# A change to a kernel

A Trainium2 kernel in Tile. Each change is traced through the code before it is run; then its result is given, and at the end why.

## The inputs

From the reference program:

~~~python
D_MODEL = 2048
BATCH = 1
SEQ = 256
DEPTH = 1
D_MIX = D_MODEL
D_LRU = D_MIX // 2
D_RET = D_MIX - D_LRU
LRU_BLOCKS = 8
LRU_BLOCK_W = D_LRU // LRU_BLOCKS
CONV_W = 4
LRU_C = 8.0
RET_HEADS = 8
RET_HD = D_RET // RET_HEADS
CHUNK = 128
ROPE_BASE = 10000.0
D_FF = ((8 * D_MODEL + 3 * 256 - 1) // (3 * 256)) * 256
EPS = 1e-6
SPLITS = (D_LRU, 2 * D_LRU, 2 * D_LRU + D_RET, 2 * D_LRU + 2 * D_RET, 2 * D_LRU + 3 * D_RET)
D_IN = 2 * D_LRU + 4 * D_RET
kernel_name = "hymba_rglru_retention_hybrid"
_drawn_inputs = setup_inputs
def setup_inputs(seed: int = 0) -> dict:
    key = jax.random.key(seed)
    ks = jax.random.split(key, 20)
    f32 = jnp.float32
    def nrm(k, shape, scale):
        return jax.random.normal(k, shape, f32) * scale
    u = jax.random.uniform(ks[8], (DEPTH, D_LRU), f32, 0.9, 0.999)
    s = u ** (1.0 / LRU_C)
    lru_lambda = jnp.log(s) - jnp.log1p(-s)
    return {
        "x": nrm(ks[0], (BATCH, SEQ, D_MODEL), 1.0),
        "ln1_w": 1.0 + nrm(ks[1], (DEPTH, D_MODEL), 0.02),
        "w_in": nrm(ks[2], (DEPTH, D_MODEL, D_IN), D_MODEL ** -0.5),
        "conv_w": nrm(ks[3], (DEPTH, CONV_W, D_LRU), CONV_W ** -0.5),
        "conv_b": nrm(ks[4], (DEPTH, D_LRU), 0.01),
        "gate_a_w": nrm(ks[5], (DEPTH, LRU_BLOCKS, LRU_BLOCK_W, LRU_BLOCK_W), LRU_BLOCK_W ** -0.5),
        "gate_a_b": nrm(ks[6], (DEPTH, D_LRU), 0.01),
        "gate_x_w": nrm(ks[7], (DEPTH, LRU_BLOCKS, LRU_BLOCK_W, LRU_BLOCK_W), LRU_BLOCK_W ** -0.5),
        "gate_x_b": nrm(ks[9], (DEPTH, D_LRU), 0.01),
        "lru_lambda": lru_lambda,
        "ret_gn_w": 1.0 + nrm(ks[10], (DEPTH, D_RET), 0.02),
        "w_out": nrm(ks[11], (DEPTH, D_MIX, D_MODEL), D_MIX ** -0.5),
        "ln2_w": 1.0 + nrm(ks[12], (DEPTH, D_MODEL), 0.02),
        "w_ffn_gate": nrm(ks[13], (DEPTH, D_MODEL, D_FF), D_MODEL ** -0.5),
        "w_ffn_up": nrm(ks[14], (DEPTH, D_MODEL, D_FF), D_MODEL ** -0.5),
        "w_ffn_down": nrm(ks[15], (DEPTH, D_FF, D_MODEL), D_FF ** -0.5),
        "final_norm_w": 1.0 + nrm(ks[16], (D_MODEL,), 0.02),
    }
def setup_inputs(seed=0):
    import zlib
    import numpy as np
    out = dict(_drawn_inputs(seed))
    spreads = {}
    factors = {'ln1_w': 2.929,
     'conv_b': 9.048,
     'gate_a_b': 64.0,
     'gate_x_b': 64.0,
     'ret_gn_w': 6.952,
     'ln2_w': 4.275,
     'final_norm_w': 8.456}
    for name, (base, spread) in spreads.items():
        noise = np.random.default_rng([zlib.crc32(name.encode()), seed]).standard_normal(out[name].shape)
        drawn = base * np.exp(spread * noise) if base else spread * noise
        out[name] = __import__('jax').numpy.asarray(drawn.astype(out[name].dtype))
    for name, factor in factors.items():
        out[name] = (out[name] * factor).astype(out[name].dtype)
    return out
~~~

## The kernel

This version passes the check below. Parts that the changes do not touch are left out, as marked.

~~~python
import math
from contextlib import ExitStack
import concourse.bass as bass
import concourse.tile as tile
from concourse import mybir
from concourse._compat import with_exitstack
F32 = mybir.dt.float32
F32R = mybir.dt.float32r
AF = mybir.ActivationFunctionType
ALU = mybir.AluOpType
PSUM = bass.MemoryType.PSUM
P = 128
D = 2048
S = 256
KT = D // P
DFF = 5632
FT = DFF // P
NLRU = 8
NH = 8
EPS = 1e-6
# ... lines 21 to 37 stand in the diff
    epool = early.enter_context(tc.tile_pool(name="conv", bufs=2))
    tpool = early.enter_context(tc.tile_pool(name="tmp", bufs=8))
    late = []
    pmm = ctx.enter_context(tc.tile_pool(name="pmm", bufs=4, space=PSUM))
    paux = ctx.enter_context(tc.tile_pool(name="paux", bufs=4, space=PSUM))
    counter = [0]
    def nm(s):
        counter[0] += 1
        return f"{s}_{counter[0]}"
    def act_tile(name, dt=F32):
        return apool.tile([P, 512], dt, tag="act", name=nm(name))
    def res_tile(name, dt=F32):
        return xpool.tile([P, 512], dt, tag="xh", name=nm(name))
    def late_tile(name, dt=F32):
        return late[0].tile([P, 512], dt, tag="late", name=nm(name))
    def tmp(name):
        return tpool.tile([P, S], F32, tag="tmp", name=nm(name))
    def bank(name):
        return pmm.tile([P, 512], F32, tag="mm", name=nm(name))
    def aux(name):
        return paux.tile([P, 512], F32, tag="aux", name=nm(name))
    xt = []
    for i in range(KT // 2):
        xt.append(xpool.tile([P, 512], F32, tag="xh", name=f"x_{i}"))
    small = cpool.tile([P, N_SMALL], F32, name="small")
    def xs(k):
        return xt[k // 2][:, (k % 2) * S : (k % 2) * S + S]
    ident = cpool.tile([P, P], F32, name="ident")
    ones = cpool.tile([P, P], F32, name="ones")
# ... lines 67 to 72 left out
    for _ in range(9):
        pe.matmul(ps_warm[:, :P], ones, ones, start=True, stop=True)
    def col(c):
        return small[:, c : c + 1]
    def split(dst_h, dst_l, src):
        act.copy(out=dst_h, in_=src)
        v.tensor_tensor(out=dst_l, in0=src, in1=dst_h.bitcast(F32), op=ALU.subtract)
    class Unit:
        n_loads = 2
        def __init__(self, src, pieces=1, before=None, after=None):
            self.src, self.pieces, self.before, self.after = src, pieces, before, after
            self.h, self.l = [], []
        def load(self, j):
            raw = rpool.tile([P, 1024], F32, tag="raw", name=nm("raw"))
            h = wpool.tile([P, 1024], F32R, tag="wh", name=nm("wh"))
# ... lines 88 to 101 left out
        def part(self, k, w, c0, cw):
# ... lines 103 to 106 left out
    program = []
    def mm_fm(ps, wh, wl, hl, first, last):
        pe.matmul(ps, wh, hl, start=first, stop=False)
# ... lines 110 to 120 left out
        pe.matmul(ps, ah, wh, start=first, stop=False)
        pe.matmul(ps, ah, wl, start=False, stop=False)
        pe.matmul(ps, al, wh, start=False, stop=last)
    def halves(ps, dst):
        act.copy(out=dst, in_=ps[:, S : 2 * S])
        v.tensor_tensor(out=dst, in0=ps[:, :S], in1=dst, op=ALU.add)
    def fm_tile(unit, acts, order, post, one=False, room=bank):
        def run():
            ps = room("fm")
            for n, k in enumerate(order):
                if n == 8 and halfway:
                    halfway.pop()()
                wh, wl = unit.part(k, P, 0, P)
                if one:
                    mm_fm1(ps[:, :S], wh, wl, acts[k], n == 0, n == len(order) - 1)
                else:
                    mm_fm(ps, wh, wl, acts[k], n == 0, n == len(order) - 1)
            post(ps)
        program.append(([unit], run))
    def tm_block(units, acts, post, together=1, split=()):
        pieces = [(0, 0, 512)] + [(1, c0, cw) for c0, cw in split or [(0, 512)]]
        ps = {}
        def mm(unit, i, k, piece):
            t, c0, cw = piece
            wh, wl = unit.part(k, 512, c0, cw)
            first, last = i == 0 and k == 0, i == len(units) - 1 and k == 3
            mm_tm(ps[piece][:, c0 : c0 + cw], acts(4 * i + k), t, wh, wl, first, last)
        def chunk(first, group):
            def run():
                if first == 0:
                    for piece in pieces:
                        ps[piece] = bank("tm")
                its = [(unit, first + n, k) for n, unit in enumerate(group) for k in range(4)]
                if first + len(group) < len(units):
                    for it in its:
                        for piece in pieces:
                            mm(*it, piece)
                    return
                for piece in pieces:
                    for it in its:
                        mm(*it, piece)
                    t, c0, cw = piece
                    post(t, ps[piece], c0, cw)
# ... lines 164 to 180 left out
    def rsqrt_small(dst, var, scale, n):
        t0 = cpool.tile([P, n], F32, name=nm("rs0"))
        t1 = cpool.tile([P, n], F32, name=nm("rs1"))
        act.activation(out=t1, in_=var, func=AF.Sqrt, scale=scale, bias=eps_t)
        v.tensor_scalar(out=t0, in0=var, scalar1=scale, scalar2=EPS, op0=ALU.mult, op1=ALU.add)
        v.reciprocal(out=t1, in_=t1)
        v.tensor_tensor(out=t0, in0=t0, in1=t1, op=ALU.mult)
        v.tensor_tensor(out=t0, in0=t0, in1=t1, op=ALU.mult)
        v.tensor_scalar(out=t0, in0=t0, scalar1=-0.5, scalar2=1.5, op0=ALU.mult, op1=ALU.add)
        v.tensor_tensor(out=dst, in0=t0, in1=t1, op=ALU.mult)
    def rms_scale(sumsq, r_tok, r_bc, then=None):
        ps = aux("rms")
# ... lines 193 to 209 left out
    r2_tok = cpool.tile([P, 2], F32, name="r2_tok")
    sumsq = cpool.tile([P, 512], F32, name="sumsq")
    u = [None] * KT
    def make_u(k):
        hl = act_tile("u", F32R)
# ... lines 215 to 220 left out
    def squares():
        for i in range(KT // 2):
            sq = act_tile("sq") if i else sumsq
# ... lines 224 to 233 left out
    hs = [None] * 4
    def pair(lst, n, name):
        if lst[n // 2] is None:
            lst[n // 2] = act_tile(name)
        return lst[n // 2][:, (n % 2) * S : (n % 2) * S + S]
# ... lines 239 to 253 left out
        for _ in range(3):
# ... lines 255 to 280 left out
    def lru_gate(n):
        c = pair(xc, n, "xc")
        ps = aux("gate")
# ... lines 284 to 287 left out
        act.activation(out=r, in_=ps[:, :S], func=AF.Sigmoid, bias=col(C_BA + n))
        act.activation(out=i, in_=ps[:, S:], func=AF.Sigmoid, bias=col(C_BX + n))
        t = pair(tt, n, "tt")
        act.activation(out=t, in_=r, func=AF.Tanh, scale=c2[:, n : n + 1])
        v.tensor_scalar(out=t, in0=t, scalar1=TINY, scalar2=None, op0=ALU.max)
        pool.tensor_tensor(out=pair(iu, n, "iu"), in0=i, in1=c, op=ALU.mult)
    root = [None] * 4
    def lru_roots():
        for i in range(4):
            root[i] = act_tile("root")
            act.activation(out=root[i], in_=tt[i], func=AF.Sqrt)
    def lru_scan(n):
        t, s = pair(tt, n, "tt"), pair(root, n, "root")
        p, a, b = tmp("p"), tmp("a"), tmp("b")
        v.scalar_tensor_tensor(out=p, in0=t, scalar=1.0, in1=s, op0=ALU.add, op1=ALU.mult)
        v.reciprocal(out=p, in_=p)
        v.scalar_tensor_tensor(out=a, in0=t, scalar=1.0, in1=s, op0=ALU.subtract, op1=ALU.mult)
        v.scalar_tensor_tensor(out=a, in0=a, scalar=-1.0, in1=p, op0=ALU.mult, op1=ALU.mult)
        act.activation(out=b, in_=s, func=AF.Square)
        v.tensor_tensor(out=b, in0=b, in1=t, op=ALU.add)
# ... lines 308 to 314 stand in the diff
        v.tensor_tensor(out=g, in0=g, in1=r1, op=ALU.mult)
        act.activation(out=q, in_=g, func=AF.Square, scale=math.sqrt(0.044715))
# ... lines 317 to 326 stand in the diff
    decay = [None] * NH
    qk = {}
    vv = [None] * 4
    sg = [None] * 4
    oo = [None] * 4
    def load_ret():
        for h in range(NH):
            decay[h] = act_tile("decay")
            pool.dma_start(out=decay[h][:, :384], in_=A["decay"][h])
# ... lines 336 to 339 left out
    def qk_half(which, j, e, ps):
        t = tmp("qk")
        halves(ps, t)
        half[(which, j, e)] = t
        if e == 1:
            a, b = half.pop((which, j, 0)), t
            o = act_tile("rope")
# ... lines 347 to 351 left out
            for g in range(2):
                rows, cs = slice(64 * g, 64 * g + 64), slice(S * g, S * g + S)
# ... lines 354 to 365 left out
    def head(h):
        cs = slice(S * (h % 2), S * (h % 2) + S)
        q, k = qk[("q", h // 2)][:, cs], qk[("k", h // 2)][:, cs]
        ps = aux("sc")
# ... lines 370 to 373 left out
        def pv():
# ... lines 375 to 380 left out
            for t in range(2):
# ... lines 382 to 384 left out
                st = epool.tile([P, 6], F32, tag="st", name=nm("st"))
                v.bn_stats(out=st, in_=oo[2 * t + c][:, o : o + P])
                v.bn_aggr(out=mv[:, 8 * c + 4 * t + h % 4, :], in_=st)
        defer(1, pv)
    mv = cpool.tile([P, 16, 2], F32, name="mv")
    gr = cpool.tile([P, 16], F32, name="gr")
    gnh = cpool.tile([P, NH], F32, name="gnh")
    gm = cpool.tile([P, 16], F32, name="gm")
    def group_norm(c):
        ns = slice(8 * c, 8 * c + 8)
        rsqrt_small(gr[:, ns], mv[:, ns, 1], 1.0, 8)
        v.scalar_tensor_tensor(out=gm[:, ns], in0=mv[:, ns, 0], scalar=-1.0, in1=gr[:, ns], op0=ALU.mult, op1=ALU.mult)
        for t in range(2):
            o = oo[2 * t + c]
            for h in range(4):
                n = 8 * c + 4 * t + h
                oh = o[:, h * P : h * P + P]
                act.activation(out=oh, in_=oh, func=AF.Identity, scale=gr[:, n : n + 1], bias=gm[:, n : n + 1])
            v.tensor_tensor(out=o, in0=o, in1=sg[2 * t + c], op=ALU.mult)
        if c == 0:
            v.tensor_scalar(out=gnh, in0=small[:, C_GN : C_GN + NH], scalar1=0.5, scalar2=None, op0=ALU.mult)
    def ret_y(h):
        ps = aux("yt")
# ... lines 408 to 422 stand in the diff
            self.h, self.l = [act_tile("ah", F32R)], [act_tile("al", F32R)]
            split(self.h[0], self.l[0], f)
            if sums:
                a11, a21, a12, a22 = (f[:, n * P : n * P + P] for n in range(4))
                g = act_tile("s")
                s1, s2, s3, s4 = (g[:, n * P : n * P + P] for n in range(4))
                v.tensor_tensor(out=s1, in0=a22, in1=a21, op=ALU.subtract)
                v.tensor_tensor(out=s2, in0=a11, in1=s1, op=ALU.add)
                v.tensor_tensor(out=s3, in0=a11, in1=a21, op=ALU.subtract)
                v.tensor_tensor(out=s4, in0=a12, in1=s2, op=ALU.subtract)
                self.h.append(tile("sh", F32R))
                self.l.append(tile("sl", F32R))
                split(self.h[1], self.l[1], g)
        def __getitem__(self, which):
# ... lines 437 to 472 stand in the diff
        n_loads = 2
        def __init__(self, src, sums, before=None):
            self.src, self.sums, self.before = src, sums, before
            self.parts = {}
            self.apart = False
        def cut(self, names, raw):
            if self.apart:
                for n, name in enumerate(names):
                    self.parts[name] = act_tile("bh", F32R), act_tile("bl", F32R)
                    split(*self.parts[name], raw[:, n * 512 : n * 512 + 512])
                return
            h, l = (wpool.tile([P, 1024], F32R, tag=g, name=nm(g)) for g in ("wh", "wl"))
            split(h, l, raw)
            for n, name in enumerate(names):
                self.parts[name] = h[:, n * 512 : n * 512 + 512], l[:, n * 512 : n * 512 + 512]
        def load(self, half):
            r = rpool.tile([P, 1024], F32, tag="raw", name=nm("raw"))
            nc.sync.dma_start(out=r, in_=self.src[:, half * 1024 : half * 1024 + 1024])
            if half == 0 and self.before:
                self.before()
            if not self.sums:
# ... lines 494 to 501 left out
            self.add(r)
            self.cut(("t1", "t3"), self.ra)
            self.cut(("t2", "t4"), r)
        def add(self, r):
            b11, b12, b22, b21 = self.ra[:, :512], self.ra[:, 512:], r[:, :512], r[:, 512:]
            for dst, a, b in ((b11, b11, b12), (b12, b12, b22), (b22, b11, b22), (b21, b22, b21)):
                v.tensor_tensor(out=dst, in0=a, in1=b, op=ALU.add)
    EIGHT = (
        ("c11", "a11", "b11"), ("c12", "a11", "b12"), ("c22", "a21", "b12"), ("c21", "a21", "b11"),
        ("c11", "a12", "b21"), ("c12", "a12", "b22"), ("c22", "a22", "b22"), ("c21", "a22", "b21"),
    )
    LAST = tuple(e for c in ("c11", "c21", "c12", "c22") for e in EIGHT if e[0] == c)
    SEVEN = (
        ("p1", "a11", "b11"), ("c11", "a12", "b21"), ("c12", "s4", "b22"),
        ("p5", "s1", "t1"), ("p6", "s2", "t2"), ("p7", "s3", "t3"), ("c21", "a22", "t4"),
    )
    def room(m):
        return (aux, bank)[m % 2]
    def three(p, left, right, first, last, onto=False):
        (ah, al), (bh, bl) = left, right
# ... lines 522 to 528 stand in the diff
            todo += [(i, *e, 0, 512) for e in (SEVEN if q.sums else EIGHT if i < len(quads) - 1 else LAST)]
        for c, c0, cw, *some in tail:
            four = [(n, c, a, b, c0, cw, i) for i in range(n, len(quads)) for o, a, b in EIGHT if o == c[:3]]
            todo += four[some[0] if some else slice(None)]
        firsts, lasts = {}, {}
        for m, (_, c, *_) in enumerate(todo):
            firsts.setdefault(c, m)
            lasts[c] = m
        closed = {c: max([firsts[c]] + [m for m, e in enumerate(todo) if e[:2] < (n,) and e[1] == c]) for c in early}
        at = [0]
        def step(i):
            def run():
                while at[0] < len(todo) and todo[at[0]][0] == i:
                    m, (_, c, a, b, c0, cw, *q) = at[0], todo[at[0]]
                    if firsts[c] == m:
                        ps[c] = room(index + (c[0] == "p" or len(c) > 3))(c)
                    q = q[0] if q else i
                    right = tuple(t[:, c0 : c0 + cw] for t in quads[q].parts[b])
                    p, shut = ps[c][:, c0 : c0 + cw], closed.get(c, len(todo))
                    three(p, lefts[q][a], right, firsts[c] == m, m in (lasts[c], shut), m > shut)
                    if shut == m:
                        early[c]()
# ... lines 551 to 562 stand in the diff
                    step(n)()
            program.append((quads[n:], end))
    class Shared(Quad):
        hl = None, None
        def load(self, half):
            r = rpool.tile([P, 1024], F32, tag="raw", name=nm("raw"))
            nc.sync.dma_start(out=r, in_=self.src[:, half * 1024 : half * 1024 + 1024])
            h, l = self.hl
            if half == 0:
                self.ra = r
                h, l = self.hl = [wpool.tile([P, 1024], F32R, tag=g, name=nm(g)) for g in ("wh", "wl")]
                self.parts["b11"] = h[:, :512], l[:, :512]
                split(*self.parts["b11"], r[:, :512])
                return
            self.add(r)
            self.parts["t2"] = h[:, 512:], l[:, 512:]
            split(*self.parts["t2"], r[:, :512])
            self.cut(("t1", "t3"), self.ra)
            self.parts["t4"] = act_tile("t4h", F32R), act_tile("t4l", F32R)
            split(*self.parts["t4"], r[:, 512:])
    class Direct(Quad):
        n_loads = 1
        def __init__(self, shared):
            super().__init__(shared.src, True)
            self.shared = shared
        def load(self, half):
            r = rpool.tile([P, 1024], F32, tag="raw", name=nm("raw"))
# ... lines 590 to 610 stand in the diff
            v.tensor_tensor(out=p, in0=ps["c12"], in1=p1, op=ALU.subtract)
            v.tensor_tensor(out=q, in0=p, in1=ps["c22"], op=ALU.subtract)
# ... lines 613 to 677 stand in the diff
                for t, g in enumerate(gated):
                    o = c * S + t * P
# ... lines 680 to 706 stand in the diff
                    else:
                        defer(2, lambda b=b: turn(b))
        return post
    fw = [None] * 4
    def load_fw():
        for c in range(4):
            fw[c] = late_tile("fw")
            nc.sync.dma_start(out=fw[c], in_=A["final_norm_w"][c * 512 : c * 512 + 512].partition_broadcast(P))
    ssq = cpool.tile([P, 2, 5], F32, name="ssq")
    pre = cpool.tile([P, 2], F32, name="pre")
    m3 = cpool.tile([P, 2], F32, name="m3")
    r3 = cpool.tile([P, 2], F32, name="r3")
    rw3 = cpool.tile([P, 2], F32, name="rw3")
    dl = [None] * (FT // 2)
    def down_block(d):
        ps = {}
        def make(p):
            dl[p] = Left(ff[p], p in SUMMED_DOWN, res_tile if p == SUMMED_DOWN[-1] else act_tile)
        def tile_of(c):
            return 2 * d + int(c[2]) - 1, int(c[1]) - 1
        def into(c, a, b=None, op=ALU.add):
            h = htok[tile_of(c)]
            t = a
            if b is not None:
                t = act_tile("part")
                v.tensor_tensor(out=t, in0=a, in1=b, op=ALU.subtract)
            v.tensor_tensor(out=h, in0=h, in1=t, op=op)
            return t
        def post(c):
            if c == "p1":
                ps["a1"] = act_tile("part")
                act.copy(out=ps["a1"], in_=ps[c])
                into("c11", ps["a1"])
            elif c == "p7":
                n = act_tile("n")
                v.tensor_tensor(out=n, in0=ps["p6"], in1=ps["a1"], op=ALU.subtract)
                into("c12", n, ps["p5"])
                m = into("c21", n, ps["p7"], ALU.subtract)
                into("c22", m, ps["p5"])
            elif c[0] == "c":
                cb, t = tile_of(c)
                if d and c[:3] == "c22":
                    c0 = S * (c == "c22b")
                    down_post(cb, t, c0, S, ps[c][:, c0 : c0 + S])
                else:
                    h = htok[cb, t]
                    v.tensor_tensor(out=h, in0=ps[c], in1=h, op=ALU.add)
                    down_post(cb, t, 0, 512)
        n = FT // 2
        quads = [
            Quad(A["w_down"][d * n + i], i in SUMMED_DOWN, (lambda i=i: make(i)) if d == 0 else None) for i in range(n)
        ]
        if d:
            quads[-1].apart = quads[-2].apart = True
        tail = [("c11", 0, 512), ("c12", 0, 512), ("c21", 0, 512)]
        def half_over():
            h = htok[3, 1][:, S:]
            act.copy(out=h, in_=ps["c22"][:, S:])
            v.tensor_tensor(out=ps["c22b"][:, S:], in0=ps["c22b"][:, S:], in1=h, op=ALU.add)
        early = {}
        if d:
            early["c22"] = lambda: v.tensor_tensor(out=ps["c22"], in0=ps["c22"], in1=htok[3, 1], op=ALU.add)
            early["c22b"] = half_over
            tail[:0] = [("c22b", S, S, slice(0, 1))]
# ... lines 771 to 777 stand in the diff
        f = fw[cb][:, c0 : c0 + cw]
        n = cb + (c0 > 0)
        j = act_tile("junk")
        act.activation(out=j[:, :cw], in_=src, func=AF.Square, accum_out=ssq[:, t, n : n + 1])
        p = pre[:, t : t + 1]
        if cb < 3:
            pool.tensor_tensor(out=h, in0=h, in1=f, op=ALU.mult)
            if cb == 2:
                if t == 0:
                    act.activation(out=warm, in_=ssq[:, t, n : n + 1], func=AF.Sqrt)
                v.tensor_reduce(out=p, in_=ssq[:, t, :3], axis=mybir.AxisListType.X, op=ALU.add)
                v.tensor_scalar(out=p, in0=p, scalar1=1.0 / D, scalar2=EPS, op0=ALU.mult, op1=ALU.add)
            return
        if c0 + cw < 512:
            v.tensor_scalar(out=p, in0=ssq[:, t, n : n + 1], scalar1=1.0 / D, scalar2=p, op0=ALU.mult, op1=ALU.add)
            v.tensor_tensor(out=h, in0=src, in1=f, op=ALU.mult)
            return
        q, r, w = ssq[:, t, n : n + 1], r3[:, t : t + 1], m3[:, t : t + 1]
        act.activation(out=r, in_=q, func=AF.Sqrt, scale=1.0 / D, bias=p)
        v.tensor_scalar(out=w, in0=q, scalar1=1.0 / D, scalar2=p, op0=ALU.mult, op1=ALU.add)
        v.tensor_tensor(out=h, in0=src, in1=f, op=ALU.mult)
# ... lines 799 to 827 left out
        act.copy(out=vv[2 * t], in_=ps)
# ... lines 829 to 841 left out
    for n in range(NLRU):
        def post(ps, n=n):
            defer(max(1, 4 - n), lambda: lru_in(n, ps))
            defer(max(9, 12 - n), lambda: lru_gate(n))
            if n == NLRU - 1:
                defer(10, lru_roots)
                for m in range(NLRU):
                    defer((12, 15, 18, 20, 22, 24, 26, 28)[m], lambda m=m: lru_scan(m))
        fm_tile(Unit(A["w_lx"][n]), u, range(KT), post, room=aux if n in (2, 3, 6, 7) else bank)
    first = [True]
    for which in ("k", "q"):
        for j in range(4):
            for e in range(2):
                def post(ps, which=which, j=j, e=e):
                    if first[0]:
                        rope_tables()
                        first[0] = False
                    if (which, j, e) == ("q", 1, 0):
                        load_ret()
                    qk_half(which, j, e, ps)
                fm_tile(Unit(A["w_" + which][2 * j + e]), u, range(KT), post)
    tm_block([Unit(A["w_v"][4 + i]) for i in range(4)], lambda k: u[k], lambda t, ps, c0, cw: v_out(1, t, ps))
    for c in range(2):
        def post(t, ps, c0, cw, c=c):
            rg_out(c, t, ps)
            if t == 1:
                defer(2, lambda: group_norm(c))
                for h in range(4):
                    defer(4 + h // 2, lambda h=h: ret_y(4 * c + h))
        tm_block([Unit(A["w_rg"][4 * c + i]) for i in range(4)], lambda k: u[k], post)
# ... lines 872 to 887 stand in the diff
    loads = [(un, j) for units, _ in program for un in units for j in range(un.n_loads)]
    done, need = 0, 0
    for step, (units, run) in enumerate(program):
        need += sum(un.n_loads for un in units)
        while done < min(len(loads), need + AHEAD):
            un, j = loads[done]
            un.load(j)
            done += 1
        if head_at <= step < head_at + NH:
            head(step - head_at)
        run()
# ... lines 899 to 901 left out
def _fm(w, np):
    k, n = w.shape
    return w.reshape(k // P, P, n // P, P).transpose(2, 1, 0, 3).reshape(n // P, P, k)
def _tm(w, np):
# ... lines 906 to 908 left out
def _sides(w):
    k, n = w.shape
    a = w.reshape(k, n // 1024, 2, 512)
    return (a[:, :, e].reshape(k, n // 2) for e in range(2))
def _quads(left, right, np):
    k, n = left.shape
    a, b = (w.reshape(k // 256, 2, P, n // 512, 512).transpose(3, 0, 1, 2, 4) for w in (left, right))
    q = np.stack([a[:, :, 0], b[:, :, 0], b[:, :, 1], a[:, :, 1]], axis=3)
    return q.reshape(n // 512 * (k // 256), P, 2048)
# ... lines 918 to 924 left out
def kernel(**inputs):
# ... lines 926 to 928 left out
    f32 = np.float32
    g = {k: np.asarray(a) for k, a in inputs.items()}
    w_in = g["w_in"][0]
    seg = [w_in[:, i * 1024 : i * 1024 + 1024] for i in range(6)]
    rope = _rope_order(np)
    def cols(a):
        return a.reshape(-1, P).T
    arrays = {
        "x": g["x"][0].T.reshape(KT // 2, 2, P, S).transpose(0, 2, 1, 3).reshape(KT // 2, P, 512),
        "small": np.concatenate(
# ... lines 939 to 941 left out
            ],
            axis=1,
        ),
        "gates": np.stack([g["gate_a_w"][0], g["gate_x_w"][0]], axis=1)
        .reshape(4, 2, 2, P, P).transpose(0, 3, 1, 2, 4).reshape(4, P, 512),
        "w_lx": _fm(seg[0], np),
        "w_lg": _fm(seg[1], np),
        "w_q": _fm(seg[2][:, rope], np),
# ... lines 950 to 956 stand in the diff
    }
    pos = np.arange(S, dtype=f32)
    inv = (f32(10000.0) ** (-np.arange(0, P, 2, dtype=f32) / f32(P))).astype(f32)
    ang = (pos[:, None] * inv[None, :]).astype(f32)
    trig = np.concatenate([np.cos(ang).T, np.sin(ang).T], axis=1).astype(f32)
    arrays["trig"] = np.concatenate([trig, trig], axis=0)
    lg = np.log1p(-np.exp2(-5.0 - np.arange(NH, dtype=np.float64)))
    i, j = np.arange(S)[None, :], np.arange(P)[:, None]
    dec = np.where(i >= j, np.exp(lg[:, None, None] * np.maximum(i - j, 0)), 0.0) * P**-0.5
    arrays["decay"] = np.concatenate([dec, dec[:, :, :P]], axis=2).astype(f32)
    arrays["ident"] = np.eye(P, dtype=f32)
    nc = bacc.Bacc("TRN2", target_bir_lowering=False, num_devices=1)
    feed, aps = {}, {}
    for name, a in arrays.items():
        a = np.ascontiguousarray(a)
        feed[f"in_{name}"] = a
        aps[name] = nc.dram_tensor(f"in_{name}", a.shape, mybir.dt.from_np(a.dtype), kind="ExternalInput").ap()
    out = nc.dram_tensor("out", (S, D), F32, kind="ExternalOutput").ap()
# ... lines 975 to 977 left out
    return r.results[0]["out"].reshape(1, S, D)
~~~

## The check

Each version is built for the chip and then run in the instruction-level simulator with its race detector on. The run must end, and the outputs must be finite and agree with the reference within bounds. A version can fail by a data race, a semaphore race, a deadlock, NaN or inf, wrong values, a read of memory that it has not written, or a refusal by the build. The simulator fills memory that was never written with NaN and refuses most reads of bytes that still belong to an earlier tile. Tile gives a tile its slot at its first write; tiles of one tag take their slots in the order in which the code first writes them, while other ready work may be reordered; a deadlock over slots is found when the kernel is built. The race detector takes semaphore waits and drains, with what follows from them, as order. Queue order serves between TensorE's matmuls and transposes, except in the row-tile case below; on another engine it does not order a compute instruction's write after an earlier compute instruction's read, whatever the distance. It also counts as data races, when nothing orders them, two engines on one PSUM bank and 32-partition quadrant, reads included; two matmuls from different row tiles of one tiling mode into one bank and quadrant; and two Pool instructions in which different Q7 cores both read or both write the same 16 partitions, the cores being counted from each operand's start partition. A wait on an engine's compute instruction covers its earlier compute instructions. Most reads of SBUF or PSUM bytes last written under another tensor's name are refused, padding included.

## Change 1, to the kernel above

~~~diff
--- before.py
+++ after.py
@@ -21,17 +21,18 @@
 TINY = 1e-30
 C_LN1, C_LN2, C_CW, C_CB, C_BA, C_BX, C_LAM, C_GN = 0, 16, 32, 64, 72, 80, 88, 96
 N_SMALL = 104
-SUMMED = (2, 3, 4)
-SUMMED_MORE = (1, 2, 3, 4)
-SUMMED_FIRST = (2,)
+SUMMED = ((), (4, 5, 6), (2, 3)) + ((1, 2, 3), (0, 1, 2, 3)) * 4 + ((1, 2, 3), (1, 2, 3))
+SUMMED_OUT, SUMMED_FFN = (4, 5, 6), (0, 1, 2, 3)
+PLAIN = ((4, 5, 6, 7, 0, 1, 2, 3),) * 2 + (tuple(range(8)),) * 11
+STEPS = ("ppsppsppspp", "pdpsdpsdpp", "pdpsdpspspp") + ("pspsdpsdpsdp", "psdpsdpsddp") * 4 + ("psdpsdpsdpp", "pdpdpdpp")
 SUMMED_DOWN = (2, 5, 8, 11, 14, 17)
 @with_exitstack
 def tile_hymba_layer(ctx: ExitStack, tc: tile.TileContext, A: dict, out: bass.AP):
     nc = tc.nc
     v, act, pool, pe = nc.vector, nc.scalar, nc.gpsimd, nc.tensor
     cpool = ctx.enter_context(tc.tile_pool(name="consts", bufs=1))
-    apool = ctx.enter_context(tc.tile_pool(name="acts", bufs=59))
-    xpool = ctx.enter_context(tc.tile_pool(name="resid", bufs=10))
+    apool = ctx.enter_context(tc.tile_pool(name="acts", bufs=61))
+    xpool = ctx.enter_context(tc.tile_pool(name="resid", bufs=8))
     rpool = ctx.enter_context(tc.tile_pool(name="raw", bufs=5))
     wpool = ctx.enter_context(tc.tile_pool(name="split", bufs=4))
     early = ctx.enter_context(ExitStack())
@@ -308,7 +309,14 @@
         v.tensor_tensor(out=b, in0=b, in1=p, op=ALU.mult)
         v.tensor_tensor(out=b, in0=b, in1=pair(iu, n, "iu"), op=ALU.mult)
         v.tensor_tensor_scan(out=pair(hs, n, "hs"), data0=a, data1=b, initial=0.0, op0=ALU.mult, op1=ALU.add)
-    y = [None] * KT
+    y, yf = [None] * (KT // 2), [None] * (KT // 2)
+    def y_half(k):
+        if k % 2 == 0:
+            yf[k // 2] = act_tile("yf")
+        return yf[k // 2][:, (k % 2) * S : (k % 2) * S + S]
+    def y_done(k):
+        if k % 2:
+            y[k // 2] = Left(yf[k // 2], k // 2 in SUMMED_OUT)
     def lru_out(n, ps):
         g, q = tmp("g"), tmp("q")
         halves(ps, g)
@@ -317,10 +325,13 @@
         v.scalar_tensor_tensor(out=q, in0=q, scalar=1.0, in1=g, op0=ALU.add, op1=ALU.mult)
         act.activation(out=q, in_=q, func=AF.Tanh, scale=math.sqrt(2.0 / math.pi))
         v.scalar_tensor_tensor(out=g, in0=q, scalar=1.0, in1=g, op0=ALU.add, op1=ALU.mult)
-        v.scalar_tensor_tensor(out=g, in0=g, scalar=0.5, in1=pair(hs, n, "hs"), op0=ALU.mult, op1=ALU.mult)
-        hl = act_tile("y", F32R)
-        split(hl[:, :S], hl[:, S:], g)
-        y[n] = hl
+        v.scalar_tensor_tensor(
+            out=y_half(n), in0=g, scalar=0.5, in1=pair(hs, n, "hs"), op0=ALU.mult, op1=ALU.mult
+        )
+        y_done(n)
+        cb, t = divmod(n, 2)
+        htok[cb, t] = res_tile("htok")
+        nc.sync.dma_start(out=htok[cb, t], in_=A["x_tok"][t * P : t * P + P, cb * 512 : cb * 512 + 512])
     trig = [None]
     cr = cpool.tile([P, S], F32, name="cr")
     sr = cpool.tile([P, S], F32, name="sr")
@@ -408,15 +419,10 @@
         for t in range(2):
             o = oo[2 * t + h // 4][:, (h % 4) * P : (h % 4) * P + P]
             pe.transpose(ps[:, t * P : t * P + P], o, ident)
-        hl = act_tile("y", F32R)
-        g = gnh[:, h : h + 1]
-        act.activation(out=hl[:, :S], in_=ps[:, :S], func=AF.Copy, scale=g)
-        v.scalar_tensor_tensor(
-            out=hl[:, S:], in0=ps[:, :S], scalar=g, in1=hl[:, :S].bitcast(F32), op0=ALU.mult, op1=ALU.subtract
-        )
-        y[NLRU + h] = hl
+        act.activation(out=y_half(NLRU + h), in_=ps[:, :S], func=AF.Copy, scale=gnh[:, h : h + 1])
+        y_done(NLRU + h)
     hh = [None] * (KT // 2)
-    hf = [None]
+    htok = {}
     class Left:
         names = ("a11", "a21", "a12", "a22", "s1", "s2", "s3", "s4")
         def __init__(self, f, sums, tile=act_tile):
@@ -437,36 +443,31 @@
             n = self.names.index(which)
             o = n % 4 * P
             return self.h[n // 4][:, o : o + P], self.l[n // 4][:, o : o + P]
-    def out_post(f, ps):
-        x = xs(f)
-        if f < KT - 2:
-            t = act_tile("op")[:, :S]
-            halves(ps, t)
-            v.tensor_tensor(out=x, in0=x, in1=t, op=ALU.add)
-        else:
-            v.tensor_tensor(out=x, in0=ps[:, :S], in1=x, op=ALU.add)
-        if f % 2 == 0:
-            hf[0] = act_tile("hf")
-        act.activation(out=hf[0][:, (f % 2) * S : (f % 2) * S + S], in_=x, func=AF.Copy, scale=col(C_LN2 + f))
-        if f % 2:
-            hh[f // 2] = Left(hf[0], f // 2 in SUMMED_MORE)
-        sq = sumsq[:, :S] if f == 0 else act_tile("sq")[:, :S]
-        act.activation(out=sq, in_=x, func=AF.Square)
-        if f:
-            v.tensor_tensor(out=sumsq[:, :S], in0=sumsq[:, :S], in1=sq, op=ALU.add)
-    def norm2():
-        ps = room(1)("rms")
-        for t in range(2):
-            pe.matmul(ps[:, 2 * t : 2 * t + 2], sumsq[:, t * P : t * P + P], ones[:, 0:2], start=True, stop=True)
-        rsqrt_small(r2_tok, ps[:, 0:4:2], 1.0 / D, 2)
-    htok = {}
-    def resid_tok(cb, room):
-        for t in range(2):
-            ps = room("ht")
-            for i in range(4):
-                pe.transpose(ps[:, i * P : i * P + P], xs(4 * cb + i)[:, t * P : t * P + P], ident)
-            htok[(cb, t)] = xpool.tile([P, 512], F32, tag="xh", name=nm("htok"))
-            act.copy(out=htok[(cb, t)], in_=ps)
+    sq2 = cpool.tile([P, 2, 4], F32, name="sq2")
+    v2 = cpool.tile([P, 2], F32, name="v2")
+    turns = []
+    def out_post(d):
+        def turn(p):
+            pt, f = room(d)("ht"), act_tile("hf")
+            for c in range(2):
+                for t in range(2):
+                    h = htok[p // 2, t][:, (p % 2) * S + c * P : (p % 2) * S + c * P + P]
+                    pe.transpose(pt[:, c * S + t * P : c * S + t * P + P], h, ident)
+            for c in range(2):
+                cs = slice(c * S, c * S + S)
+                act.activation(out=f[:, cs], in_=pt[:, cs], func=AF.Copy, scale=col(C_LN2 + 2 * p + c))
+            hh[p] = Left(f, p in SUMMED_FFN)
+        def post(c, ps):
+            cb, t = 2 * d + int(c[2]) - 1, int(c[1]) - 1
+            h = htok[cb, t]
+            v.tensor_tensor(out=h, in0=ps, in1=h, op=ALU.add)
+            act.activation(out=act_tile("junk"), in_=h, func=AF.Square, accum_out=sq2[:, t, cb : cb + 1])
+            if t:
+                turns.extend(lambda p=p: turn(p) for p in (2 * cb, 2 * cb + 1))
+            if (cb, t) == (3, 1):
+                v.tensor_reduce(out=v2, in_=sq2, axis=mybir.AxisListType.X, op=ALU.add)
+                rsqrt_small(r2_tok, v2, 1.0 / D, 2)
+        return post
     NB = DFF // 512
     ff = [None] * (FT // 2)
     class Quad:
@@ -522,7 +523,7 @@
         pe.matmul(p, ah, bh, start=first, stop=False, skip_group_check=onto)
         pe.matmul(p, ah, bl, start=False, stop=False, skip_group_check=onto)
         pe.matmul(p, al, bh, start=False, stop=last, skip_group_check=onto)
-    def block(index, quads, lefts, post, ps, tail=(), after=None, between={}, early={}, ordered=False):
+    def block(index, quads, lefts, post, ps, tail=(), early={}, ordered=False):
         n = len(quads) - (2 if tail else 0)
         todo = []
         for i, q in enumerate(quads[:n]):
@@ -551,12 +552,9 @@
                     if lasts[c] == m:
                         post(c)
                     at[0] += 1
-                if after:
-                    after(i)
             return run
         for i in range(n):
             program.append(([quads[i]], step(i)))
-            program.extend(between.get(i, ()))
         if tail:
             def end():
                 with tc.manual_schedule(engines={nc.tensor.engine}) if ordered else ExitStack():
@@ -590,21 +588,20 @@
             nc.sync.dma_start(out=r, in_=self.src[:, 1024:2048])
             self.cut(("b22", "b21"), r)
             self.parts["t4"] = self.shared.parts["t4"]
-    def gu(j, i):
-        return A["w_gu"][j * (KT // 2) + i]
-    banks = [{} for _ in range(NB)]
-    turns = []
-    summed = [SUMMED_MORE if j in (2, 4, 6, 8) else SUMMED for j in range(NB)]
-    shared = [[Shared(gu(j, i), True) for i in summed[j]] for j in range(NB)]
-    def shared_steps(j):
-        ps, n = banks[j], len(summed[j])
-        def run(m):
-            right = shared[j][m].parts
+    class Block:
+        def __init__(self, index, src, lefts, post, steps):
+            self.index, self.src, self.lefts, self.post, self.steps = index, src, lefts, post, steps
+            self.summed = SUMMED[index]
+            self.shared = [Shared(src(i), True) for i in self.summed]
+            self.ps = {}
+        def share(self, m):
+            left, right, last = self.lefts[self.summed[m]], self.shared[m].parts, m == len(self.summed) - 1
+            ps = self.ps
             for c, a, b in (("c11", "a11", "b11"), ("c22", "s1", "t1"), ("c21", "s3", "t3"), ("c12", "s2", "t2")):
                 if m == 0:
-                    ps[c] = room(j)(c)
-                three(ps[c], hh[summed[j][m]][a], right[b], m == 0, m == n - 1)
-            if m < n - 1:
+                    ps[c] = room(self.index)(c)
+                three(ps[c], left[a], right[b], m == 0, last)
+            if not last:
                 return
             p1, p, q = (act_tile(x) for x in ("p1", "p", "q"))
             act.copy(out=p1, in_=ps["c11"])
@@ -613,65 +610,41 @@
             act.copy(out=ps["c12"], in_=q)
             v.tensor_tensor(out=ps["c22"], in0=q, in1=ps["c21"], op=ALU.subtract)
             v.tensor_tensor(out=ps["c21"], in0=ps["c21"], in1=p, op=ALU.subtract)
-        return [([shared[j][m]], lambda m=m: run(m)) for m in range(n)]
-    def gate_up(j):
-        ps, post = banks[j], ffn_post(j, banks[j])
-        ahead = shared_steps(j + 1) if j + 1 < NB else []
-        plain = [i for i in range(KT // 2) if i not in summed[j]]
-        def direct(m, quad):
+        def direct(self, m, quad):
             for c, a, b in (("c11", "a12", "b21"), ("c21", "a22", "t4"), ("c12", "s4", "b22")):
-                three(ps[c], hh[summed[j][m]][a], quad.parts[b], False, False, True)
-            if m == 0 and j == NB - 1:
-                load_fw()
-        def rest(n, quad):
-            count = {}
-            for m, (c, a, b) in enumerate(EIGHT if n < len(plain) - 1 else LAST):
-                if n == 0 and m == 4:
+                three(self.ps[c], self.lefts[self.summed[m]][a], quad.parts[b], False, False, True)
+        def plain(self, i, quad, first, last):
+            ps, onto, seen = self.ps, bool(self.summed), set()
+            for n, (c, a, b) in enumerate(LAST if last else EIGHT):
+                if first and n == 4:
                     while turns:
                         turns.pop(0)()
-                    if j < 5:
-                        resid_tok(j - 1, room(j + 1))
-                count[c] = count.get(c, 0) + 1
-                last = n == len(plain) - 1 and count[c] == 2
-                three(ps[c], hh[plain[n]][a], quad.parts[b], False, last, True)
-                if last:
-                    post(c)
-        orders = {
-            (3, 0): "p0 d0 p1 d1 p2 d2 p3 p4",
-            (3, 3): "p0 s0 d0 p1 s1 d1 p2 s2 d2 p3 p4",
-            (3, 4): "p0 s0 p1 s1 d0 p2 s2 d1 p3 s3 d2 p4",
-            (4, 3): "p0 s0 d0 p1 s1 d1 p2 s2 d2 d3 p3",
-        }
-        for kind in orders[len(shared[j]), len(ahead)].split():
-            k = int(kind[1])
-            if kind[0] == "p":
-                quad = Quad(gu(j, plain[k]), False)
-                program.append(([quad], lambda n=k, quad=quad: rest(n, quad)))
-            elif kind[0] == "s":
-                program.append(ahead[k])
-            else:
-                quad = Direct(shared[j][k])
-                program.append(([quad], lambda m=k, quad=quad: direct(m, quad)))
-    def gate_up_first():
-        def after(i):
-            if i == SUMMED_FIRST[-1] + 1:
-                norm2()
-        ps = {}
-        quads = [Quad(gu(0, i), i in SUMMED_FIRST) for i in range(KT // 2)]
-        between = {SUMMED_FIRST[-1] + 1 + m: [st] for m, st in enumerate(shared_steps(1))}
-        block(0, quads, hh, ffn_post(0, ps), ps, after=after, between=between)
-    def ffn_post(j, ps):
-        part, gated = {}, [None, None]
-        def other(c, name, a, b, op=ALU.subtract):
-            part[c] = act_tile(name)
-            v.tensor_tensor(out=part[c], in0=a, in1=b, op=op)
-        def gate(t):
-            gated[t] = act_tile("gated")
-            g = part["c21" if t else "c11"]
-            act.activation(out=gated[t], in_=g, func=AF.Silu, scale=r2_tok[:, t : t + 1])
-        def up(t):
-            u, g = part["c22" if t else "c12"], gated[t]
-            v.scalar_tensor_tensor(out=g, in0=u, scalar=r2_tok[:, t : t + 1], in1=g, op0=ALU.mult, op1=ALU.mult)
+                start = c not in ps
+                if start:
+                    ps[c] = room(self.index)(c)
+                stop = last and c in seen
+                three(ps[c], self.lefts[i][a], quad.parts[b], start, stop, onto)
+                seen.add(c)
+                if stop:
+                    self.post(c, ps[c])
+        def put(self, after):
+            plain = [i for i in PLAIN[self.index] if i not in self.summed]
+            for k, kind in enumerate(self.steps):
+                if kind == "p":
+                    i, n = plain.pop(0), len(plain)
+                    quad = Quad(self.src(i), False)
+                    run = lambda i=i, quad=quad, k=k, n=n: self.plain(i, quad, k == 0, n == 0)
+                elif kind == "d":
+                    m = self.steps[:k].count("d")
+                    quad = Direct(self.shared[m])
+                    run = lambda m=m, quad=quad: self.direct(m, quad)
+                else:
+                    m = self.steps[:k].count("s")
+                    quad = after.shared[m]
+                    run = lambda m=m: after.share(m)
+                program.append(([quad], run))
+    def ffn_post(j):
+        gated = [None, None]
         def turn(b):
             pt = room(j)("ft")
             for c in range(2):
@@ -680,27 +653,15 @@
                     pe.transpose(pt[:, o : o + P], g[:, (2 * b + c) * P : (2 * b + c) * P + P], ident)
             ff[2 * j + b] = act_tile("ff")
             act.copy(out=ff[2 * j + b], in_=pt)
-        def post(c):
-            if c == "p1":
-                part["c11"] = act_tile("c11")
-                act.copy(out=part["c11"], in_=ps[c])
-            elif c == "p7":
-                n = act_tile("n")
-                v.tensor_tensor(out=n, in0=ps["p6"], in1=part["c11"], op=ALU.subtract)
-                other("c12", "c12", n, ps["p5"])
-                other("c21", "c21", n, ps["p7"])
-                other("c22", "c22", part["c21"], ps["p5"])
-            elif c[0] == "c" and c not in part:
-                part[c] = ps[c]
-            elif c in ("c11", "c12", "c22"):
-                v.tensor_tensor(out=part[c], in0=ps[c], in1=part[c], op=ALU.add)
-            elif c == "c21":
-                v.tensor_tensor(out=part[c], in0=ps[c], in1=part[c], op=ALU.subtract)
-            if c in ("c11", "c21"):
-                gate(int(c == "c21"))
-            if c in ("c12", "c22"):
-                up(int(c == "c22"))
-            if c == "c22":
+        def post(c, ps):
+            t = int(c[1]) - 1
+            r = r2_tok[:, t : t + 1]
+            if c[2] == "1":
+                gated[t] = act_tile("gated")
+                act.activation(out=gated[t], in_=ps, func=AF.Silu, scale=r)
+                return
+            v.scalar_tensor_tensor(out=gated[t], in0=ps, scalar=r, in1=gated[t], op0=ALU.mult, op1=ALU.mult)
+            if t:
                 for b in range(2):
                     if j < NB - 1:
                         turns.append(lambda b=b: turn(b))
@@ -771,7 +732,7 @@
             tail += [("c22", 0, S), ("c22b", S, S, slice(1, 4))]
         else:
             tail.append(("c22", 0, 512))
-        block(NB + d, quads, dl, post, ps, tail, early=early, ordered=d == 1)
+        block(NB + 2 + d, quads, dl, post, ps, tail, early=early, ordered=d == 1)
     def down_post(cb, t, c0, cw, src=None):
         h = htok[(cb, t)][:, c0 : c0 + cw]
         src = h if src is None else src
@@ -872,16 +833,19 @@
     head_at = len(program) - 8
     for n in range(NLRU):
         fm_tile(Unit(A["w_lg"][n]), u, range(KT), lambda ps, n=n: lru_out(n, ps))
-    order = list(range(6)) + list(range(NLRU, KT)) + [6, 7]
-    for f in range(KT):
-        fm_tile(Unit(A["w_out"][f]), y, order, lambda ps, f=f: out_post(f, ps), one=f >= KT - 2)
     def swap():
         early.close()
         late.append(ctx.enter_context(tc.tile_pool(name="late", bufs=5)))
-    program.append(([], swap))
-    gate_up_first()
-    for j in range(1, NB):
-        gate_up(j)
+    blocks = [Block(d, lambda i, d=d: A["w_out"][8 * d + i], y, out_post(d), STEPS[d]) for d in range(2)]
+    blocks += [
+        Block(2 + j, lambda i, j=j: A["w_gu"][8 * j + i], hh, ffn_post(j), STEPS[2 + j]) for j in range(NB)
+    ]
+    for b, after in zip(blocks, blocks[1:] + [None]):
+        if b.index == 2:
+            program.append(([], swap))
+        b.put(after)
+        if b.index == NB:
+            program.append(([], load_fw))
     for d in range(2):
         down_block(d)
     AHEAD = 3
@@ -950,7 +914,8 @@
         "w_k": _fm(seg[3][:, rope], np),
         "w_v": _tm(seg[4], np),
         "w_rg": _tm(seg[5], np),
-        "w_out": _fm(g["w_out"][0], np),
+        "x_tok": g["x"][0],
+        "w_out": _quads(*_sides(g["w_out"][0]), np),
         "w_gu": _quads(g["w_ffn_gate"][0], g["w_ffn_up"][0], np),
         "w_down": _quads(*_sides(g["w_ffn_down"][0]), np),
         "final_norm_w": g["final_norm_w"],
~~~

### Trace

1. The diff, hunk by hunk.
 - Constants: `SUMMED`, `PLAIN` and `STEPS` become tables over 13 blocks. `SUMMED_DOWN` is untouched. Pool `acts` goes 59 -> 61 and `resid` (tag "xh") 10 -> 8.
 - `lru_out`: y halves go to fp32 "yf" act tiles. Each n takes a "xh" tile `htok[cb, t]` and loads it from `x_tok`.
 - `ret_y`: writes `y_half(8 + h)` from a PSUM aux tile.
 - `out_post`: adds PSUM to htok, accumulates squares in `sq2`, queues transposes into `hh`. `norm2` and `resid_tok` go.
 - `block`: `after` and `between` are dropped.
 - Class `Block`: share, direct and plain steps over four banks of `room(index)`.
 - `ffn_post`: reads PSUM directly.
 - Down blocks: index NB + 2 + d.
 - Program: two out blocks, `swap`, ten FFN blocks, `load_fw`, the last FFN block.
 - Host: `x_tok` added, `w_out` in quads.

2. Space. Both pools hold [128, 512] fp32 tiles, 2048 bytes per partition. Before, 59 + 10 = 69; after, 61 + 8 = 69. `sq2` and `v2` add 32 and 8 bytes before padding. Growth is small.

3. Do the step tables match? Index 0, "ppsppsppspp": eight p, three s, and `SUMMED[1]` has three. Index 1, "pdpsdpsdpp": five p, three d, two s, against `SUMMED[2]` of two. Index 2: six p, two d, three s. Index 3: five p, three d, four s. Index 4: four p, four d, three s. Index 11: five p, three d, three s. Index 12: five p, three d, no s, so `after=None` is never touched. Lengths are 3 + 8 + 2 = 13 for both tables, and the blocks number 2 + 11 = 13. The counts agree.

4. Are `y` and `hh` set before use? `y_done(k)` fires at odd k, making `y[k // 2]` a Left. `SUMMED_OUT` (4, 5, 6) gives sums for just the y that block 1 shares. Block 0 starts with 4, 5, 6, 7 and ends with 0 to 3. Posts of block 0 queue turns for p = 0..3, popped at block 1's first plain, n == 4. The share steps of block 2 inside block 1 use `hh[2]` and `hh[3]`, already made. Turns p = 4..7 pop in block 2's first plain, which itself uses `hh[0]`. Ordering in the code closes this.

5. Is the layout of `Left` on y right? `yf` column (k % 2) * 256 + t * 128 is k-half then token half. a11 = k0, t0; a21 = k0, t1; a12 = k1, t0. That matches `_quads`, where b21 is the second k row. In `turn`, `htok[p // 2, t]` columns (p % 2) * 256 + c * 128 are features 256p + 128c, and the scale is `C_LN2 + 2 * p + c`. Correct.

6. PSUM starts. Block 0 has `SUMMED[0] = ()`, so onto is False, and each c starts with start=True when it first enters `ps`. Block 1 gets banks in `share(0)` with start=True. After its last share the combinations are written back by ScalarE and VectorE, and later matmuls use start=False. The Trainium skill's PSUM page says such engine writes leave the bits alone, so a matmul without the first flag adds where TensorE had set them; share wrote all 512 columns of each bank. The adds are right.

7. The "xh" tag, by hand. The writers in code order: `x_0` .. `x_7`, eight tiles in slots 0..7. The printed late readers of `xs` (old `out_post`, `resid_tok`) are gone, so the x tiles can end once the printed early users finish. Then `lru_out(0..7)`: `htok[0,0]`, `[0,1]`, `[1,0]`, .. `[3,1]`, eight tiles, each taking a slot of a finished x. All eight slots now hold htok.

8. Is there a ninth "xh" tile? `res_tile` is used elsewhere: `dl[p] = Left(ff[p], p in SUMMED_DOWN, res_tile if p == SUMMED_DOWN[-1] else act_tile)`. `SUMMED_DOWN[-1]` is 17. `Left.__init__` with sums runs `self.h.append(tile("sh", F32R))` and `self.l.append(tile("sl", F32R))`. With tile=res_tile these are two more tiles of tag "xh". `make(17)` is the `before` of quad 17 of down block 0, called at its half 0 load; its first write is `split(self.h[1], self.l[1], g)`.

9. Can any htok be released by then? `htok[2, t]` and `htok[3, t]` hold the residual for down block 1: `into` and the final adds read them through `tile_of`, cb = 2 and 3. `htok[0, t]` and `htok[1, t]` are updated in down block 0, at summed quads and after the tail quads 20 and 21. Quad 17 comes before those tails. So all eight still have later users.

10. Could the wait resolve later in the run? "sh" needs a slot before its first write. Quad 17's seven products use s1, s2, s3 of `dl[17]`, so they wait on it. The c11 and c12 sums of block 0 close only in the tail, after those matmuls in code order on TensorE, and their posts use htok[0, t] and htok[1, t]. The release of `htok[1,0]` thus depends on c12 matmuls that follow, in the same bank, quad 17's s4 product, which needs "sh". `htok[2,*]` and `htok[3,*]` depend on block 1, which also uses `dl[17]`. Each release needs the very tile that waits. A cycle.

11. The old count as a cross-check: eight htok plus sh and sl make ten, equal to the old `bufs=10`. The new pool gives eight, and the two extra act slots belong to another pool and tag, so they cannot serve "xh". Left-out lines 799-827 hold the end of `down_post`; even if they release tiles, that comes after the cb = 3 sums, beyond the cycle.

12. The remaining places: htok DMAs write slots of x tiles after tracked readers, and `junk` is only written. `load_fw` takes four of the five late slots, after `swap`. Neither gives a fault.

13. Weighing. Tables, layouts and PSUM flags hold. The ten-tiles-in-eight-slots cycle is certain on every schedule, since tiles of one tag are placed in code order and none of the eight htok can end before sh is written. It is forecast to be met when the build schedules the first down block, as a deadlock over slots.

Verdict before the run: it deadlocks (chance of passing: 4 in 100).

### Result

The version deadlocked.

~~~text
DeadlockException: Deadlock detected!
Tile sh_1855_8777 (needed by I-8779, InstTensorCopy from kernel.py::79) is waiting for a slot of tag 'xh' of pool 'resid' (bufs=8); all of that tag's slots are held by htok_553_2769, htok_567_2850, htok_578_2908, htok_598_2991, htok_614_3062, htok_626_3123, htok_637_3181, htok_649_3242.
Tile wh_1872_8863 (needed by I-8865, InstTensorCopy from kernel.py::79) is waiting for a slot of tag 'wh' of pool 'split' (bufs=4); all of that tag's slots are held by wh_1860_8811, wh_1862_8819, wh_1864_8823, wh_1869_8833.
Tile raw_1895_8958 (needed by I-8959, InstDMACopy from kernel.py::491) is waiting for a slot of tag 'raw' of pool 'raw' (bufs=5); all of that tag's slots are held by raw_1871_8861, raw_1874_8867, raw_1884_8912, raw_1887_8918, raw_1892_8952.
If the tiles on a line above must be live at the same time, raise bufs= for their tag or give some of them another tag.
  line 940, in kernel: with tile.TileContext(nc, schedule_with_timeline_sim=True) as tc:
~~~

## Trying a fix

Steps 8 to 10 hold: `sh_1855_8777` waits for tag `xh`, bufs=8, behind the eight `htok` tiles. The `wh` and `raw` lines queue behind it. The repair here moves both `sh` and `sl` of `dl[17]` into `acts`, which change 1 enlarged by two, rather than enlarge total space.

~~~diff
--- before.py
+++ after.py
@@ -683,5 +683,5 @@
         ps = {}
         def make(p):
-            dl[p] = Left(ff[p], p in SUMMED_DOWN, res_tile if p == SUMMED_DOWN[-1] else act_tile)
+            dl[p] = Left(ff[p], p in SUMMED_DOWN)
         def tile_of(c):
             return 2 * d + int(c[2]) - 1, int(c[1]) - 1
~~~

With the default `act_tile`, tag `xh` carries only the x tiles and the eight `htok`. In `acts`, the 22 Lefts hold 44 + 12 = 56 tiles, leaving 5 of 61, as 54 of 59 left 5 before. Both pools still total 69 tiles. The risks are a slot wait among transient `act` tiles, the small constants added near the space limit, and a race or wrong value that the deadlock hid. None is visible in the printed lines. Chance of passing: 86 in 100.

The patched version passed the check.

The run confirms that both tiles fit in `acts` at 61 and that the "wh" and "raw" waits went away with their pools untouched; the passed check leaves open how the patched version behaves on a chip, where it was not run. The patch cures the fault and gives up no part of change 1. The `tile` argument of `Left` now goes unused in the printed calls, which is harmless.

## Why change 1 failed

The deciding rule is that a tile takes its slot at its first write and frees it only after its last user. It comes from the stated Tile rules and the message. Before the change, `bufs=10` held the eight htok together with the two extra tiles of `dl[17]`, so `res_tile` was safe there. Moving those two into the enlarged `acts` removes the cycle.

On a chip. The build stops while the instructions are being ordered, so no program exists and nothing reaches a chip.

The trace in hindsight. The forecast was right. Steps 8 to 10 decided it, with step 11's count of ten against eight.

Step 9 is false where it says htok is updated "at summed quads". `post(c)` runs only at `lasts[c]`, and "p1", "p5", "p6" and "p7" all end in quad 17, so `into` runs in that quad alone. Step 10 is inexact in "seven products use s1, s2, s3": in `SEVEN`, four of the seven read a summed part, namely s4, s1, s2 and s3. Step 10 is also false where it gives the posts of c11 and c12 both values of t: by `tile_of`, c11 uses `htok[0, 0]` and c12 uses `htok[1, 0]`, while `htok[0, 1]` and `htok[1, 1]` belong to c21 and c22, which close in the same tail. None of these slips weakens the cycle.

The other counts hold on recount: thirteen blocks, the step letters, 69 slots and eight htok.

The message settles that the eight holders are all htok and that "sh" is the first waiter. The patched version keeps the code of steps 3 to 6, which settles the doubts about the step tables, the layout and the PSUM flags for this check. Step 11 speaks of left-out lines but does not rest on them.

To carry over. When a change lowers `bufs` of a pool, list every allocator call that reaches its tag, those passed as an argument included. At the first write of each such tile, count the tiles of the tag that still have later users.
